# A change to a kernel

A Trainium2 kernel in raw Bass for eight cores. Each change is traced through the code before it is run; then its result is given, and at the end why.

## The inputs

From the reference program:

~~~python
D_MODEL = 2048
BATCH = 1
SEQ = 128
DEPTH = 1
DEC_BATCH = 1
DEC_SEQ = 512
PAST_LEN = 128
GRID_W = 64
D_A = 1024
H_B = 32
HEAD_DIM = 64
D_B = H_B * HEAD_DIM
LORA_W = 96
LORA_A = 96
LORA_G = 256
N_DIR = 2
PEER_HEADS = 8
N_KEYS = 128
N_EXPERTS = N_KEYS * N_KEYS
D_KEY = 256
HALF_KEY = D_KEY // 2
PEER_TOPK = 16
TOKEN_BLOCK = 128
RMS_EPS = 1e-6
GN_EPS = 64e-5
IN_WIDTHS = (D_A, D_A, D_A, D_B, D_B, D_B, LORA_W, LORA_W, LORA_A, LORA_A, LORA_G, D_MODEL, D_MODEL)
D_IN = 3 * D_A + 3 * D_B + 2 * LORA_W + 2 * LORA_A + LORA_G + 2 * D_MODEL
kernel_name = "hybrid_conv_rwkv7_peer_prefix_dit"
_drawn_inputs = setup_inputs
def setup_inputs(seed: int = 0) -> dict:
    key = jax.random.key(seed)
    ks = iter(jax.random.split(key, 32))
    nrm = lambda shape, s: jax.random.normal(next(ks), shape, jnp.float32) * s
    L = DEPTH
    return {
        "x_prompt": nrm((BATCH, SEQ, D_MODEL), 1.0),
        "x_sample": nrm((DEC_BATCH, DEC_SEQ, D_MODEL), 1.0),
        "state_rwkv": nrm((DEC_BATCH, L, N_DIR, H_B, HEAD_DIM, HEAD_DIM), 0.5),
        "c": nrm((DEC_BATCH, D_MODEL), 1.0),
        "c_ctx": nrm((D_MODEL,), 1.0),
        "w_ada": nrm((L, D_MODEL, 6 * D_MODEL), 0.5 * D_MODEL ** -0.5),
        "b_ada": nrm((L, 6 * D_MODEL), 0.01),
        "norm1_g": 1.0 + nrm((L, D_MODEL), 0.1),
        "norm2_g": 1.0 + nrm((L, D_MODEL), 0.1),
        "w_in": nrm((L, D_MODEL, D_IN), D_MODEL ** -0.5),
        "conv_w": nrm((L, 3, D_A), 0.5),
        "w_out_a": nrm((L, D_A, D_MODEL), D_A ** -0.5),
        "w0": nrm((L, N_DIR, D_B), 1.0),
        "w_up": nrm((L, N_DIR, LORA_W, D_B), 0.5 * LORA_W ** -0.5),
        "a0": nrm((L, N_DIR, D_B), 0.1),
        "a_up": nrm((L, N_DIR, LORA_A, D_B), 0.5 * LORA_A ** -0.5),
        "g_up": nrm((L, LORA_G, D_B), LORA_G ** -0.5),
        "k_k": 0.85 + nrm((L, D_B), 0.05),
        "k_a": 1.0 + nrm((L, D_B), 0.05),
        "r_k": nrm((L, H_B, HEAD_DIM), 0.1),
        "ln_g": 1.0 + nrm((L, D_B), 0.1),
        "ln_b": nrm((L, D_B), 0.01),
        "w_o": nrm((L, D_B, D_MODEL), D_B ** -0.5),
        "w_mix": nrm((L, D_MODEL, D_MODEL), D_MODEL ** -0.5),
        "w_q": nrm((L, D_MODEL, PEER_HEADS * D_KEY), D_MODEL ** -0.5),
        "sub_keys": nrm((L, 2, PEER_HEADS, N_KEYS, HALF_KEY), HALF_KEY ** -0.5),
        "u_tab": nrm((L, N_EXPERTS, D_MODEL), D_MODEL ** -0.5),
        "v_tab": nrm((L, N_EXPERTS, D_MODEL), 0.5),
        "final_g": 1.0 + nrm((D_MODEL,), 0.1),
    }
def setup_inputs(seed=0):
    import zlib
    import numpy as np
    out = dict(_drawn_inputs(seed))
    spreads = {}
    factors = {'state_rwkv': 8.0, 'b_ada': 2.871, 'k_k': 26.677, 'ln_g': 4.888, 'ln_b': 47.477}
    for name, (base, spread) in spreads.items():
        noise = np.random.default_rng([zlib.crc32(name.encode()), seed]).standard_normal(out[name].shape)
        drawn = base * np.exp(spread * noise) if base else spread * noise
        out[name] = __import__('jax').numpy.asarray(drawn.astype(out[name].dtype))
    for name, factor in factors.items():
        out[name] = (out[name] * factor).astype(out[name].dtype)
    return out
~~~

## The kernel

This version passes the check below. Parts that the changes do not touch are left out, as marked.

~~~python
from contextlib import ExitStack
import numpy as np
import concourse.bass as bass
from concourse import mybir
F32 = mybir.dt.float32
F32R = mybir.dt.float32r
U32 = mybir.dt.uint32
ALU = mybir.AluOpType
ACT = mybir.ActivationFunctionType
AX = mybir.AxisListType
P = 128
N_CORES = 8
D = 2048
KT = D // P
# ... lines 15 to 23 left out
PEER_HEADS = 8
N_KEYS = 128
TOPK = 16
UK = 8
MOD_EARLY, MOD_PE = 2 * KT, 12
WIDE = P
# ... lines 30 to 33 left out
NO = OWN_S + OWN_P
# ... lines 35 to 54 left out
def halves(ap):
    return ap.rearrange("p (a n) -> p a n", a=2)
# ... lines 57 to 63 left out
        self.hi_done = nc.alloc_semaphore(name + "_hi_done")
        self.lo_done = nc.alloc_semaphore(name + "_lo_done")
        self.used = nc.alloc_semaphore(name + "_used")
    def load(self, sync, r, slot):
        if r:
            sync.wait_ge(self.lo_done, 2 * r + slot - 1)
        sync.dma_start(self.raw[:, slot, :], self.dram[2 * self.order[r] + slot]).then_inc(self.loaded[slot], 16)
# ... lines 71 to 97 left out
    CHUNK, PARTS, PART_SLOTS, ROW_SLOTS, W_SLOTS = 512, 4, 3, 3, 2
# ... lines 99 to 111 left out
        sb = lambda name, *shape, dt=F32: ctx.enter_context(nc.sbuf_tensor("fr_" + name, [P, *shape], dt))
        sem = lambda name: nc.alloc_semaphore("fr_" + name)
        ada, prod, sq = scratch
        rows = sb("rows", ROW_SLOTS, D)
        cond, sig, padded, ident, ones = sb("cond", KT, 2), sb("sig", KT, 2), sb("padded", KT, P), sb("ident", P), sb("ones", P)
# ... lines 117 to 127 left out
        small_loaded, sig_done, zeroed, cond_done = (sem(n) for n in ("small", "sig", "zeroed", "cond_done"))
# ... lines 129 to 133 left out
        part_done, copied, turned, tile_done = (sem(n) for n in ("part_done", "copied", "turned", "tile"))
        gain_done, amp_done, shift_done = (sem(n) for n in ("gain_done", "amp", "shift"))
        chunk_added = sem("chunk_added")
        affine, hi_done, lo_done, used = (sem(n) for n in ("affine", "hi", "lo", "used"))
# ... lines 138 to 140 left out
        block = ctx.enter_context(nc.Block())
# ... lines 142 to 296 left out
        def _(pool):
            def split_weights(u):
                pool.wait_ge(w_hi_done, u + 1)
                if u >= W_SLOTS:
                    pool.wait_ge(used, 2 * (u - W_SLOTS + 1))
                pool.tensor_tensor(packed(w_lo, u), raw_of(u), packed(w_hi, u).bitcast(F32), ALU.subtract
                                   ).then_inc(w_lo_done, 1)
            for u in range(N_W):
                split_weights(u)
# ... lines 306 to 388 left out
    bank, first, end = kind[-1]
# ... lines 390 to 394 left out
def project(nc, io, name, dram, tiles, x_hi, x_lo, order, late=None, mi=None):
    with ExitStack() as ctx:
        sem = lambda n: nc.alloc_semaphore(name + n)
        ws = WeightStream(nc, ctx, name + "_w", dram, order)
# ... lines 399 to 411 left out
        block = ctx.enter_context(nc.Block())
# ... lines 413 to 426 left out
            def _(pool):
                mi.load_constants(pool, io)
                for s in range(2):
                    pool.wait_ge(stored[s], 16 * 3 * PAIRS // 2)
                mi.load_first_group(pool, io)
                pool.wait_ge(mi.group_loaded, 16 * 5 * PAIRS)
        @block.tensor
        def _(pe):
            for r in range(N):
                if r >= 2:
                    pe.wait_ge(copied, r - 1)
                for slot in range(2):
                    ws.products(pe, r, slot, ps[:, r % 2], x_hi, x_lo, tiles[r][1])
# ... lines 440 to 517 left out
        sb = lambda name, *shape: ctx.enter_context(nc.sbuf_tensor("r_" + name, [P, *shape], F32))
        self.masks, self.causal = sb("masks", LEVELS_DONE + 1, TOK), sb("causal", 2, TOK)
        self.ident, self.eye64 = sb("ident", P), sb("eye64", TOK)
# ... lines 521 to 526 left out
        self.const_loaded, self.low_done, self.made = (nc.alloc_semaphore("mi_" + n) for n in ("const", "low", "made"))
        self.group_loaded = nc.alloc_semaphore("mi_group")
    def load_constants(self, pool, io):
        half = lambda f: slice(f * TOK, (f + 1) * TOK)
        const = lambda dst, src: pool.dma_start(dst, src).then_inc(self.const_loaded, 16)
        const(self.kv[:, 0], io["dirs"])
        const(self.low[:].rearrange("p k d t -> p (k d) t"), io["lora"].rearrange("n p t -> p n t"))
        for dst, src in ((self.ident, "ident"), (self.head_ones, "r_head_ones"), (self.par, "r_par"), (self.ends, "ends"),
                         (self.stays, "stays")):
# ... lines 536 to 555 left out
        for part in (self.sel_own[0:TOK], self.sel_c[TOK:P, 0], self.sel_c[0:TOK, 1]):
# ... lines 557 to 568 left out
        def sb(name, *shape, dt=F32):
            return ctx.enter_context(nc.sbuf_tensor("r_" + name, [P, *shape], dt))
        sem = lambda name: nc.alloc_semaphore("r_" + name)
        masks, causal, ident, eye64, lm, head_ones, par = mi.masks, mi.causal, mi.ident, mi.eye64, mi.lm, mi.head_ones, mi.par
# ... lines 573 to 579 left out
        tok = sb("tok", NS, 5, W)
# ... lines 581 to 591 left out
        bank = ctx.enter_context(nc.psum_tensor("r_bank", [P, 6, 512], F32))
# ... lines 593 to 608 left out
        block = ctx.enter_context(nc.Block())
        after = lambda names, i, name: len(names) * i + names.index(name) + 1
# ... lines 611 to 615 left out
        half = lambda f: slice(f * TOK, (f + 1) * TOK)
        cols = lambda c: slice(c * TOK, (c + 1) * TOK)
# ... lines 618 to 622 left out
        both = lambda t: t.rearrange("p (a n) -> p a n", a=2)
# ... lines 624 to 1260 left out
        def _(pool):
            pool.wait_ge(ready, READY)
            for k in range(2):
                prepare_pool(pool, k, 0)
            for i in range(N_GROUPS):
                inverse_pool(pool, i, lambda k: prepare_pool(pool, k, i + 1) if i + 1 < N_GROUPS else None)
# ... lines 1267 to 1304 left out
def finish_rwkv(nc, io, gd, y):
    PIECES = ((0, 6), (6, 12), (12, 16))
    with ExitStack() as ctx:
        sb = lambda s, *shape: ctx.enter_context(nc.sbuf_tensor("f_" + s, [P, *shape], F32))
        sem = lambda s: nc.alloc_semaphore("f_" + s)
        own = sb("own", N_GROUPS, PAIRS, 2, NO)
        head_mean, gain, shift, g_up = sb("head_mean", P), sb("gain", NJ), sb("shift", NJ), sb("g_up", 2, D)
# ... lines 1312 to 1314 left out
        loaded, summed, centred, squared, square_sums, rooted, gate_done, step, log_done = (
            sem(n) for n in ("loaded", "summed", "centred", "squared", "square_sums", "rooted", "gate", "step", "log"))
        block = ctx.enter_context(nc.Block())
# ... lines 1318 to 1322 left out
        def _(sync):
            sync.dma_start(own[:], io["own_out"].rearrange("g p a s t -> p g a s t")).then_inc(loaded, 16)
            for dst, src in ((head_mean, "head_mean"), (gain, "ln_g"), (shift, "ln_b"), (g_up, "g_up"), (eps, "eps")):
                sync.dma_start(dst[:], io[src]).then_inc(loaded, 16)
        @block.gpsimd
        def _(pool):
            pool.memset(y[:, :, NO:], 0.0)
# ... lines 1330 to 1370 left out
class WeightRing:
    SLOTS = 4
    def __init__(self, nc, ctx, dram):
# ... lines 1374 to 1376 left out
        self.used = nc.alloc_semaphore("own_w_used")
        self.first = self.end = self.issued = 0
    def stage(self, count):
        self.first, self.end = self.end, self.end + count
        return self
    def load(self, sync):
        for u in range(self.issued, min(self.end + self.SLOTS, self.count)):
            if u >= self.SLOTS:
                sync.wait_ge(self.used, u - self.SLOTS + 1)
            sync.dma_start(self.raw[:, u % self.SLOTS, :], self.dram[u]).then_inc(self.loaded[u % self.SLOTS], 16)
            self.issued = u + 1
    def wait_used(self, eng, n):
        eng.wait_ge(self.used, self.first + n)
    def product(self, pe, r, out, x, n, first=0, tiles=KT):
        u = self.first + r
        pe.wait_ge(self.loaded[u % self.SLOTS], 16 * (u // self.SLOTS + 1))
        for k in range(tiles):
            w = self.raw[:, u % self.SLOTS, (first + k) * P:(first + k + 1) * P]
            last = pe.matmul(out, w, x[:, k, 0:n], start=(k == 0), stop=(k == tiles - 1))
        return last
def norm_own(nc, io, name, x, n, groups, gain, scale, shift, out, x_dram=None, out_dram=None, stored=None, ws=None):
    QUARTERS, KQ = 4, KT // 4
    with ExitStack() as ctx:
        sb = lambda s, *shape: ctx.enter_context(nc.sbuf_tensor(name + s, [P, *shape], F32))
        sem = lambda s: nc.alloc_semaphore(name + s)
# ... lines 1402 to 1405 left out
        amp_done, rooted, rstd_done, step = sem("amp_done"), sem("rooted"), sem("rstd_done"), sem("step")
        block = ctx.enter_context(nc.Block())
        STEPS = 1 + (2 * len(groups) if scale is not None else 1)
# ... lines 1409 to 1433 left out
        def _(pe):
            pe.wait_ge(loaded, 48)
            for q in range(QUARTERS):
                pe.wait_ge(squared, q + 1)
                for k in range(KQ):
                    last = pe.matmul(ps[:, 0:n], ones[:], sq[:, q % 2, k, :], start=(q == 0 and k == 0),
                                     stop=(q == QUARTERS - 1 and k == KQ - 1))
                last.then_inc(summed, 1)
# ... lines 1442 to 1468 left out
def conv_own(nc, io, ws, h, z_out):
    with ExitStack() as ctx:
        sb = lambda s, *shape: ctx.enter_context(nc.sbuf_tensor("a_" + s, [P, *shape], F32))
        sem = lambda s: nc.alloc_semaphore("a_" + s)
# ... lines 1473 to 1478 left out
        block = ctx.enter_context(nc.Block())
# ... lines 1480 to 1491 left out
        STEPS = 8
        @block.gpsimd
        def _(pool):
            pool.memset(z_out[:, :, NO:], 0.0)
        @block.sync
        def _(sync):
            sync.dma_start(taps[:], io["conv_w"]).then_inc(consts_loaded, 16)
            sync.dma_start(edges[:], io["edges"]).then_inc(consts_loaded, 16)
            ws.load(sync)
        @block.tensor
        def _(pe):
            for j in range(ZT):
                for s in range(3):
                    if j >= 2:
                        pe.wait_ge(*((c_copied, j - 1), (z_done, 2 * (j - 1)), (conv_done, STEPS * (j - 1)))[s])
                    n = WIDE if s == 2 else max(width(j), WIDE)
                    ws.product(pe, 3 * j + s, ps[:, j % 2, s, 0:n], h, n).then_inc(ws.used, 1)
        @block.scalar
        def _(act):
            for j in range(ZT):
                ws.wait_used(act, 3 * j + 1)
                if j >= 2:
                    act.wait_ge(z_done, 2 * (j - 1))
                act.activation(c[:, j % 2, 0:width(j)], ps[:, j % 2, 0, 0:width(j)], ACT.Copy).then_inc(c_copied, 1)
# ... lines 1516 to 1536 left out
def gates_own(nc, io, ws, h, z, gated_a, gate_b, gd):
    UNITS = 5
    with ExitStack() as ctx:
        sem = lambda s: nc.alloc_semaphore("g_" + s)
        ws.stage(UNITS * KT // 2 + 2)
        sig = ctx.enter_context(nc.sbuf_tensor("g_sig", [P, 2, NO], F32))
        ps = ctx.enter_context(nc.psum_tensor("g_ps", [P, 2, 3, 512], F32))
        sig_done, gated = sem("sig"), sem("gated")
        block = ctx.enter_context(nc.Block())
        @block.sync
        def _(sync):
            ws.load(sync)
        @block.tensor
        def _(pe):
            for i in range(KT // 2):
# ... lines 1552 to 1556 left out
                for s in range(2):
                    if i:
                        pe.wait_ge(sig_done, 4 * (i - 1) + 2 * (s + 1))
                    for e in (1, 2):
                        ws.product(pe, UNITS * i + 2 * s + e, ps[:, s, e, 0:WIDE], h, WIDE).then_inc(ws.used, 1)
            pe.wait_ge(sig_done, 2 * KT)
            for e in range(2):
                ws.product(pe, UNITS * KT // 2 + e, ps[:, e, 1, 0:WIDE], h, WIDE).then_inc(ws.used, 1)
# ... lines 1565 to 1577 left out
        def _(dve):
            for n in range(KT):
                s = n % 2
                dve.wait_ge(sig_done, 2 * n + 1)
                dve.tensor_tensor(gated_a[:, n, :], sig[:, s, :], ps[:, s, 0, 0:NO], ALU.mult).then_inc(gated, 1)
def merge_own(nc, io, ws, y, gated_a, gate_b, merged):
    with ExitStack() as ctx:
        sem = lambda s: nc.alloc_semaphore("mg_" + s)
# ... lines 1586 to 1588 left out
        block = ctx.enter_context(nc.Block())
        @block.gpsimd
        def _(pool):
            pool.memset(merged[:, :, NO:], 0.0)
        @block.sync
        def _(sync):
            ws.load(sync)
        @block.tensor
        def _(pe):
            for n in range(KT):
                if n >= 2:
                    pe.wait_ge(gated, n - 1)
                ws.product(pe, n, ps[:, n % 2, 0:WIDE], y, WIDE).then_inc(ws.used, 1)
        @block.vector
        def _(dve):
            for n in range(KT):
                ws.wait_used(dve, n + 1)
                dve.tensor_tensor(merged[:, n, 0:NO], gate_b[:, n, :], ps[:, n % 2, 0:NO], ALU.mult).then_inc(gated, 1)
                dve.wait_ge(gated, n + 1)
                dve.tensor_tensor(merged[:, n, 0:NO], merged[:, n, 0:NO], gated_a[:, n, :], ALU.add).then_inc(summed, 1)
def mix_own(nc, io, ws, merged, gate1, x1):
    with ExitStack() as ctx:
        sem = lambda s: nc.alloc_semaphore("mx_" + s)
# ... lines 1612 to 1614 left out
        block = ctx.enter_context(nc.Block())
        @block.sync
        def _(sync):
            sync.dma_start(x1, io["x_ext"][:, :, 0:NO]).then_inc(x_loaded, 16)
            ws.load(sync)
        @block.tensor
        def _(pe):
            for n in range(KT):
                if n >= 2:
                    pe.wait_ge(added, 2 * (n - 1))
                ws.product(pe, n, ps[:, n % 2, 0:WIDE], merged, WIDE).then_inc(ws.used, 1)
        @block.vector
        def _(dve):
            dve.wait_ge(x_loaded, 16)
            for n in range(KT):
                ws.wait_used(dve, n + 1)
# ... lines 1631 to 1801 stand in the diff
            sem(n) for n in ("spread", "scored", "gelu", "zeroed", "weighed", "out_done", "out_copied", "out_turned", "added"))
# ... lines 1803 to 1817 stand in the diff
                                        ).then_inc(u_loaded[s], 16)
                if t >= SLOTS:
                    pool.wait_ge(out_done, t - SLOTS + 1)
                pool.indirect_dma_start(v[:, s, :], None, io["v_tab"], bass.IndirectOffsetOnAxis(ids[:, t:t + 1], 0)
# ... lines 1822 to 1835 stand in the diff
                    if t == 0:
# ... lines 1837 to 1842 stand in the diff
                        pe.matmul(place, pick_one[:, t % 2, :], h_hi[:, col], start=True, stop=False)
                        last = pe.matmul(place, pick_one[:, t % 2, :], h_lo[:, col], start=False, stop=True)
                    last.then_inc(spread, 1)
# ... lines 1846 to 1866 stand in the diff
                    last = pe.transpose(turned_back(a, b)[:, (k - a) * NO:(k - a + 1) * NO], out_rows[:, k * P:(k + 1) * P],
                                        ident[0:NO, 0:NO])
# ... lines 1869 to 1912 stand in the diff
                    if half or t:
# ... lines 1914 to 1924 stand in the diff
                    dve.tensor_tensor(out[:, a:b, t0:t1], turned_back(a, b).rearrange("p (k t) -> p k t", t=NO)[:, :, t0:t1],
                                      gate2[:, a:b, col:col + 1].to_broadcast((P, b - a, t1 - t0)), ALU.mult).then_inc(added, 1)
            dve.wait_ge(added, 2 * len(PIECES))
            dve.tensor_tensor(x1, x1, out[:], ALU.add).then_inc(added, 1)
def phase(build_phase, nc, *args, **kwargs):
    with nc.cleanup_on_exit():
        build_phase(nc, *args, **kwargs)
def program(nc, io):
    y_stored, state_stored = nc.alloc_semaphore("y_stored"), nc.alloc_semaphore("state_stored")
    with ExitStack() as outer:
        keep = lambda n, *shape: outer.enter_context(nc.sbuf_tensor(n, [P, *shape], F32))
        mod = keep("mod", 6 * KT, 2)
        tiles = lambda q: mod[:, q * KT:(q + 1) * KT, :]
        shift1, scale1, gate1, shift2, scale2, gate2 = (tiles(q) for q in range(6))
        with ExitStack() as mixer:
            with ExitStack() as shared:
                scratch = [shared.enter_context(nc.sbuf_tensor("fr_" + n, [P, *shape], F32))
# ... lines 1942 to 1945 left out
            h_hi = ctx.enter_context(nc.sbuf_tensor("h_hi", [P, KT, NT], F32R))
            with nc.sbuf_tensor("x_in", [P, KT, NT], F32) as x:
                pass
            h_lo = ctx.enter_context(nc.sbuf_tensor("h_lo", [P, KT, NT], F32R))
# ... lines 1950 to 1953 left out
            phase(project, nc, io, "kvr", io["w_kvr"], [kvr[n] for n in order], h_hi, h_lo, order, late=(mod, cond_rows), mi=mi)
            ctx.close()
            phase(rwkv, nc, io, mi, state_stored)
        ws = WeightRing(nc, outer, io["w_own"])
        x1 = keep("x1", KT, NO)
        gated_a, gate_b = keep("gated_a", KT, NO), keep("gate_b", KT, NO)
        gd = keep("gd", 2, NO)
        with nc.sbuf_tensor("h_own", [P, KT, NE], F32) as h_own, nc.sbuf_tensor("z_own", [P, ZT, WIDE], F32) as z_own:
            with nc.sbuf_tensor("x_ext", [P, KT, NE], F32) as x_ext:
                phase(norm_own, nc, io, "n0_", x_ext[:], NE, EXT_GROUPS, io["norm1_g"], scale1, shift1, h_own[:],
                      x_dram=io["x_ext"], ws=ws)
            phase(conv_own, nc, io, ws, h_own, z_own)
            phase(gates_own, nc, io, ws, h_own, z_own, gated_a, gate_b, gd)
        with nc.sbuf_tensor("y_own", [P, KT, WIDE], F32) as y_own, nc.sbuf_tensor("merged", [P, KT, WIDE], F32) as merged:
            phase(finish_rwkv, nc, io, gd, y_own)
            phase(merge_own, nc, io, ws, y_own, gated_a, gate_b, merged)
            phase(mix_own, nc, io, ws, merged, gate1, x1[:])
# ... lines 1971 to 1978 stand in the diff
def column_tiles(w, k=P):
    K, N = w.shape
    return w.reshape(K // P, P, N // k, k).transpose(2, 1, 0, 3)
def units(t):
    n, p, k, m = t.shape
    return t.reshape(n, p, k // UK, UK * m).transpose(0, 2, 1, 3).reshape(-1, P, UK * P)
# ... lines 1985 to 1988 left out
def by_core(x_prompt, x_sample, core, inputs):
    prompt, sample = x_prompt[0], x_sample[0]
    s, p = core * OWN_S, core * OWN_P
    before, after = max(p - 1, 0), min(p + OWN_P, T_PROMPT - 1)
# ... lines 1993 to 1995 left out
    first, last = float(core > 0), float(core < N_CORES - 1)
# ... lines 1997 to 2004 left out
    natural, turned = np.eye(OWN_S), np.eye(OWN_S)[::-1]
# ... lines 2006 to 2015 left out
def layout(x_prompt, x_sample, state_rwkv, c, c_ctx, w_ada, b_ada, norm1_g, norm2_g, w_in, conv_w,
# ... lines 2017 to 2021 left out
    pe_part, rows = w_ada[0][:, :MOD_PE * P], w_ada[0][:, MOD_PE * P:]
# ... lines 2023 to 2028 left out
    part = [w[:, a:b] for a, b in zip(cuts[:-1], cuts[1:])]
# ... lines 2030 to 2057 left out
    f["iota"] = np.tile(np.arange(P, dtype=np.float32), (P, 1))
# ... lines 2059 to 2069 left out
    io = {n: nc.dram_tensor("in_" + n, a.shape, mybir.dt.from_np(a.dtype), kind="ExternalInput").ap()
          for n, a in {**shared, **own[0]}.items()}
    for n, shape in SCRATCH.items():
        io[n] = nc.dram_tensor("s_" + n, shape, F32, kind="Internal").ap()
    for n, shape in OUTPUTS.items():
        io[n] = nc.dram_tensor("out_" + n, shape, F32, kind="ExternalOutput").ap()
# ... lines 2076 to 2083 left out
~~~

## The check

Each version is built for the chip and then run in the instruction-level simulator with its race detector on. The run must end, and the outputs must be finite and agree with the reference within bounds. A version can fail by a data race, a semaphore race, a deadlock, NaN or inf, wrong values, a read of memory that it has not written, or a refusal by the build. The simulator fills memory that was never written with NaN and refuses most reads of bytes that still belong to an earlier tile.

## Change 1, to the kernel above

~~~diff
--- before.py
+++ after.py
@@ -1631,171 +1631,50 @@
                 for col, t0, t1 in OWN_GROUPS:
                     dve.scalar_tensor_tensor(x1[:, n, t0:t1], ps[:, n % 2, t0:t1], gate1[:, n, col:col + 1],
                                              x1[:, n, t0:t1], ALU.mult, ALU.add).then_inc(added, 1)
-def top_experts(nc, io, ws, h2, picks):
-    H = PEER_HEADS
+GROUPS_OF_HEADS, TURN_AT, EXP_AT = 2, 14, {5: 0, 8: 1, 11: 2, 13: 3}
+def select_experts(nc, io, ws, h2, picks, x1, gate2):
+    H, G = PEER_HEADS, GROUPS_OF_HEADS
     LOWEST = -3.4e38
-    NB = 1
+    SLOTS = 4
+    HALF_D = D // 2
+    HG = H // G
+    NPK = P // G
+    NR = NO // G
+    STEPS = G * NR
     with ExitStack() as ctx:
         tok = lambda n, *shape, dt=F32: ctx.enter_context(nc.sbuf_tensor("t_" + n, [NO, *shape], dt))
-        sem = lambda n: nc.alloc_semaphore("t_" + n)
-        ws.stage(2 * H)
-        keys = ctx.enter_context(nc.sbuf_tensor("t_keys", [P, 2 * H, N_KEYS], F32))
-        q = ctx.enter_context(nc.sbuf_tensor("t_q", [P, 2, NO], F32))
-        iota, scores, rest = tok("iota", TOPK), tok("scores", 2, NB, N_KEYS), tok("rest", NB, N_KEYS)
-        val, idx, idx_f = tok("val", 2, NB, TOPK), tok("idx", 2, NB, TOPK, dt=U32), tok("idx_f", 2, NB, TOPK)
-        cand, cand_rest = tok("cand", NB, TOPK * TOPK), tok("cand_rest", NB, TOPK * TOPK)
-        top, pos = tok("top", NB, TOPK), tok("pos", NB, TOPK, dt=U32)
-        ab, ab_f = tok("ab", 2, NB, TOPK, dt=U32), tok("ab_f", 2, NB, TOPK)
-        chosen = tok("chosen", 2, NB * TOPK, TOPK)
-        carrier = tok("carrier", TOPK)
-        res, total = tok("res", 3, NB, TOPK), tok("total", NB)
-        q_ps = ctx.enter_context(nc.psum_tensor("t_q_ps", [P, 2, 512], F32))
-        s_ps = ctx.enter_context(nc.psum_tensor("t_s_ps", [P, 2, 512], F32))
-        const_loaded, q_copied, scored, s_copied, ranked = (
-            sem("const"), sem("q_copied"), sem("scored"), sem("s_copied"), sem("ranked"))
-        step, shifted, exp_done, widened = sem("step"), sem("shifted"), sem("exp"), sem("widened")
-        block = ctx.enter_context(nc.Block())
-        @block.gpsimd
-        def _(pool):
-            pool.memset(h2[:, :, NO:], 0.0).then_inc(widened, 1)
-        @block.sync
-        def _(sync):
-            sync.dma_start(keys[:], io["sub_keys"]).then_inc(const_loaded, 16)
-            sync.dma_start(iota[:], io["iota"][0:NO, 0:TOPK]).then_inc(const_loaded, 16)
-            ws.load(sync)
-        @block.tensor
-        def _(pe):
-            pe.wait_ge(const_loaded, 32)
-            pe.wait_ge(widened, 1)
-            def scores_of(r):
-                pe.wait_ge(q_copied, r + 1)
-                if r >= 2:
-                    pe.wait_ge(s_copied, r - 1)
-                pe.matmul(s_ps[0:NO, r % 2, 0:N_KEYS], q[:, r % 2, :], keys[:, r, :], start=True, stop=True
-                          ).then_inc(scored, 1)
-            for r in range(2 * H):
-                if r >= 2:
-                    pe.wait_ge(q_copied, r - 1)
-                ws.product(pe, r, q_ps[:, r % 2, 0:WIDE], h2, WIDE).then_inc(ws.used, 1)
-                if r >= 1:
-                    scores_of(r - 1)
-            scores_of(2 * H - 1)
-        def exp_of(act, i):
-            act.wait_ge(shifted, i + 1)
-            act.activation(res[:, 2], top[:], ACT.Exp).then_inc(exp_done, 1)
-        @block.scalar
-        def _(act):
-            for r in range(2 * H):
-                half = r % 2
-                ws.wait_used(act, r + 1)
-                if r >= 2:
-                    act.wait_ge(scored, r - 1)
-                act.activation(q[:, half, :], q_ps[:, half, 0:NO], ACT.Copy).then_inc(q_copied, 1)
-                act.wait_ge(scored, r + 1)
-                if r >= 2:
-                    act.wait_ge(ranked, r - 1)
-                act.activation(scores[:, half, 0], s_ps[0:NO, half, 0:N_KEYS], ACT.Copy).then_inc(s_copied, 1)
-                if r % 2 and r >= 3:
-                    exp_of(act, r // 2 - 1)
-            exp_of(act, H - 1)
-        @block.vector
-        def _(dve):
-            STEPS = 20
-            def body(i):
-                done, used = [0], [0]
-                def wait_apart(semaphore, value):
-                    dve.wait_ge(semaphore, value)
-                    dve.tensor_copy(carrier[:, used[0]:used[0] + 1], iota[:, 0:1])
-                    used[0] += 1
-                def after_steps():
-                    wait_apart(step, STEPS * i + done[0])
-                def finish(instruction):
-                    done[0] += 1
-                    instruction.then_inc(step, 1)
-                def rank(v, n, src, left):
-                    for b in range(NB):
-                        last = dve.max(v[:, b, 0:8], src[:, b, :])
-                    finish(last)
-                    after_steps()
-                    for b in range(NB):
-                        dve.max_index(n[:, b, 0:8], v[:, b, 0:8], src[:, b, :])
-                    for b in range(NB):
-                        last = dve.match_replace(left[:, b, :], v[:, b, 0:8], src[:, b, :], LOWEST)
-                    finish(last)
-                    after_steps()
-                    for b in range(NB):
-                        last = dve.max(v[:, b, 8:16], left[:, b, :])
-                    finish(last)
-                    after_steps()
-                    for b in range(NB):
-                        last = dve.max_index(n[:, b, 8:16], v[:, b, 8:16], left[:, b, :])
-                    return last
-                for half in range(2):
-                    wait_apart(s_copied, 2 * i + half + 1)
-                    rank(val[:, half], idx[:, half], scores[:, half], rest).then_inc(ranked, 1)
-                dve.wait_ge(ranked, 2 * i + 2)
-                grid = (NO, NB, TOPK, TOPK)
-                pairs = lambda t: t.rearrange("p b (x y) -> p b x y", x=TOPK)
-                finish(dve.tensor_tensor(pairs(cand[:]), val[:, 0, :, :, None].to_broadcast(grid),
-                                         val[:, 1, :, None, :].to_broadcast(grid), ALU.add))
-                after_steps()
-                finish(rank(top, pos, cand, cand_rest))
-                dve.wait_ge(step, STEPS * i + done[0])
-                dve.tensor_scalar(ab[:, 0], pos[:], 4, None, ALU.logical_shift_right)
-                finish(dve.tensor_scalar(ab[:, 1], pos[:], TOPK - 1, None, ALU.bitwise_and))
-                finish(dve.tensor_tensor(cand[:, :, 0:TOPK], top[:], top[:, :, 0:1].to_broadcast((NO, NB, TOPK)),
-                                         ALU.subtract))
-                dve.tensor_copy(idx_f[:], idx[:])
-                dve.wait_ge(step, STEPS * i + done[0])
-                dve.tensor_copy(top[:], cand[:, :, 0:TOPK]).then_inc(shifted, 1)
-                finish(dve.tensor_copy(ab_f[:], ab[:]))
-                dve.wait_ge(step, STEPS * i + done[0])
-                flat = (NO, NB * TOPK, TOPK)
-                for n in range(2):
-                    last = dve.tensor_tensor(chosen[:, n], iota[:, None, :].to_broadcast(flat),
-                                             ab_f[:, n].rearrange("p b k -> p (b k)")[:, :, None].to_broadcast(flat),
-                                             ALU.is_equal)
-                finish(last)
-                dve.wait_ge(step, STEPS * i + done[0])
-                for n in range(2):
-                    view = chosen[:, n].rearrange("p (b k) m -> p b k m", b=NB)
-                    last = dve.tensor_tensor(view, view, idx_f[:, n, :, None, :].to_broadcast(grid), ALU.mult)
-                finish(last)
-                dve.wait_ge(step, STEPS * i + done[0])
-                dve.tensor_reduce(res[:, 0:2].rearrange("p n b k -> p (n b k)"),
-                                  chosen[:].rearrange("p n s m -> p (n s) m"), AX.X, ALU.add)
-                dve.wait_ge(exp_done, i + 1)
-                finish(dve.tensor_reduce(total[:], res[:, 2], AX.X, ALU.add))
-                dve.wait_ge(step, STEPS * i + done[0])
-                finish(dve.reciprocal(total[:], total[:]))
-                dve.wait_ge(step, STEPS * i + done[0])
-                finish(dve.tensor_tensor(res[:, 2], res[:, 2], total[:, :, None].to_broadcast((NO, NB, TOPK)), ALU.mult))
-                dve.wait_ge(step, STEPS * i + done[0])
-                finish(dve.tensor_copy(picks[:, :, i, :], res[:].rearrange("p n b k -> p (n b) k")))
-                assert done[0] == STEPS, done
-            dve.wait_ge(const_loaded, 32)
-            for i in range(0, H):
-                body(i)
-def experts_own(nc, io, h2, picks, x1, gate2):
-    SLOTS = 4
-    HALF_D = D // 2
-    with ExitStack() as ctx:
         sb = lambda s, *shape, dt=F32: ctx.enter_context(nc.sbuf_tensor("e_" + s, [P, *shape], dt))
         sem = lambda s: nc.alloc_semaphore("e_" + s)
-        ident = sb("ident", P)
-        ids_f = ctx.enter_context(nc.sbuf_tensor("e_ids_f", [NO, P], F32))
-        ids, weights = sb("ids", NO, dt=U32), sb("weights", NO)
+        ws.stage(2 * H)
+        keys, q, ident = sb("keys", 2 * H, N_KEYS), sb("q", 2, NO), sb("ident", P)
+        iota, scores, rest = tok("iota", TOPK), tok("scores", 2 * H, N_KEYS), tok("rest", N_KEYS)
+        val, idx, idx_f = tok("val", 2, TOPK), tok("idx", 2, TOPK, dt=U32), tok("idx_f", 2, TOPK)
+        cand, cand_rest = tok("cand", TOPK * TOPK), tok("cand_rest", TOPK * TOPK)
+        top, pos, shift = tok("top", TOPK), tok("pos", TOPK, dt=U32), tok("shift", TOPK)
+        ab, ab_f = tok("ab", 2, TOPK, dt=U32), tok("ab_f", 2, TOPK)
+        chosen, place = tok("chosen", 2, TOPK, TOPK), tok("place", 2, TOPK)
+        soft, total, carrier = tok("soft", 2, TOPK), tok("total", 1), tok("carrier", TOPK)
+        ids_f = tok("ids_f", G, NPK)
+        ids, weights = sb("ids", STEPS, dt=U32), sb("weights", STEPS, G)
         h_hi, h_lo, pick_one = sb("h_hi", D, dt=F32R), sb("h_lo", D, dt=F32R), sb("pick_one", 2, P, dt=F32R)
         u, v = sb("u", SLOTS, D), sb("v", SLOTS, D)
         prod = sb("prod", HALF_D)
-        score, hidden = sb("score", NO, 2), sb("hidden", NO)
-        act_out = sb("act", 2, 2 * NO - 1)
-        out_rows = ctx.enter_context(nc.sbuf_tensor("e_out_rows", [NO, D], F32))
+        score, hidden = sb("score", STEPS, 2), sb("hidden", STEPS)
+        CENTRE = NR - 1
+        act_out = sb("act", 2, NO + NR - 1)
+        out_rows = tok("out_rows", D)
         out = sb("out", KT, NO)
         h_ps = ctx.enter_context(nc.psum_tensor("e_h_ps", [P, 2, HALF_D], F32))
         o_ps = ctx.enter_context(nc.psum_tensor("e_o_ps", [P, 4, 512], F32))
-        const_loaded, ids_done, turned, ids_ready, weights_ready = (
-            sem("const"), sem("ids"), sem("turned"), sem("ids_ready"), sem("weights_ready"))
+        q_ps = lambda r: h_ps[:, 0, (r % 2) * 512:(r % 2) * 512 + WIDE]
+        s_ps = h_ps[0:NO, 1, 0:N_KEYS]
+        turned_at = lambda g: 512 if g == 0 else 0
+        ids_ps = lambda g: h_ps[:, 1, turned_at(g):turned_at(g) + NR]
+        weights_ps = lambda g: h_ps[:, 1, turned_at(g) + NR:turned_at(g) + 2 * NR]
+        const_loaded, ident_loaded, q_copied, scored_keys, s_copied = (
+            sem(n) for n in ("const", "ident_loaded", "q_copied", "scored_keys", "s_copied"))
+        step, shifted, exp_done, widened, normed = (sem(n) for n in ("step", "shifted", "exp", "widened", "normed"))
+        turned, ids_ready, weights_ready = (sem(n) for n in ("turned", "ids_ready", "weights_ready"))
         h_turned, hi_done, lo_done, one_ready = sem("h_turned"), sem("hi"), sem("lo"), sem("one_ready")
         u_loaded, v_loaded = ([sem(f"{t}_loaded{s}") for s in range(SLOTS)] for t in "uv")
         spread, scored, gelu_done, zeroed, weighed, out_done, out_copied, out_turned, added = (
@@ -1803,15 +1682,25 @@
         block = ctx.enter_context(nc.Block())
         PIECES = ((0, 6), (6, 12), (12, 16))
         turned_back = lambda a, b: h_ps[:].rearrange("p a n -> p (a n)")[:, a // 6 * 512:a // 6 * 512 + (b - a) * NO]
+        PARTS = 5
+        part_at = lambda t: (HG + t // PARTS, t % PARTS) if t < (H - HG) * PARTS else None
+        ids_at = lambda t: (t + 1) // (HG * PARTS) if t < (H - HG) * PARTS and (t + 1) % (HG * PARTS) == 0 else None
+        assert all(ids_at(g * HG * PARTS - 1) == g and g * HG * PARTS - 1 < g * NR - SLOTS for g in range(1, G))
         @block.sync
         def _(sync):
-            sync.dma_start(ident[:], io["ident"]).then_inc(const_loaded, 16)
+            sync.dma_start(keys[:], io["sub_keys"]).then_inc(const_loaded, 16)
+            sync.dma_start(iota[:], io["iota"][0:NO, 0:TOPK]).then_inc(const_loaded, 16)
+            sync.dma_start(ident[:], io["ident"]).then_inc(ident_loaded, 16)
+            ws.load(sync)
         @block.gpsimd
         def _(pool):
+            pool.memset(h2[:, :, NO:], 0.0).then_inc(widened, 1)
+            pool.memset(weights[:], 0.0).then_inc(zeroed, 1)
             pool.memset(act_out[:], 0.0).then_inc(zeroed, 1)
-            pool.wait_ge(ids_ready, 1)
-            for t in range(NO):
+            for t in range(STEPS):
                 s = t % SLOTS
+                if t % NR == 0:
+                    pool.wait_ge(ids_ready, t // NR + 1)
                 if t >= SLOTS:
                     pool.wait_ge(scored, 2 * (t - SLOTS + 1))
                 pool.indirect_dma_start(u[:, s, :], None, io["u_tab"], bass.IndirectOffsetOnAxis(ids[:, t:t + 1], 0)
@@ -1822,14 +1711,39 @@
                                         ).then_inc(v_loaded[s], 16)
         @block.tensor
         def _(pe):
-            pe.wait_ge(const_loaded, 16)
-            pe.wait_ge(ids_done, 2)
-            pe.transpose(o_ps[:, 0, 0:NO], ids_f[:], ident[0:NO, 0:NO])
-            pe.transpose(o_ps[:, 1, 0:NO], picks[:, 2].rearrange("p h k -> p (h k)"), ident[0:NO, 0:NO]
-                         ).then_inc(turned, 1)
-            for k in range(KT):
-                last = pe.transpose(h_ps[:, k // 8, (k % 8) * P:(k % 8 + 1) * P], h2[:, k, :], ident[:])
-            last.then_inc(h_turned, 1)
+            pe.wait_ge(const_loaded, 32)
+            pe.wait_ge(widened, 1)
+            def scores_of(r):
+                pe.wait_ge(q_copied, r + 1)
+                if r >= 1:
+                    pe.wait_ge(s_copied, r)
+                pe.matmul(s_ps, q[:, r % 2, :], keys[:, r, :], start=True, stop=True).then_inc(scored_keys, 1)
+            def turn_picks(g):
+                pe.wait_ge(normed, (g + 1) * HG)
+                flat = picks[:, 2, g * HG:(g + 1) * HG, :].rearrange("p h k -> p (h k)")
+                for j in range(G):
+                    rows = slice(j * NPK, (j + 1) * NPK)
+                    of_token = ident[0:NO, j * NR:(j + 1) * NR]
+                    pe.matmul(ids_ps(g)[rows, :], ids_f[:, g, :], of_token, start=True, stop=True)
+                    last = pe.matmul(weights_ps(g)[rows, :], flat, of_token, start=True, stop=True)
+                last.then_inc(turned, 1)
+            for r in range(2 * H):
+                if r >= 2:
+                    pe.wait_ge(q_copied, r - 1)
+                ws.product(pe, r, q_ps(r), h2, WIDE).then_inc(ws.used, 1)
+                if r >= 1:
+                    scores_of(r - 1)
+                if r == 3:
+                    pe.wait_ge(ident_loaded, 16)
+                    for k in range(KT):
+                        last = pe.transpose(o_ps[:, k // 4, (k % 4) * P:(k % 4 + 1) * P], h2[:, k, :], ident[:])
+                    last.then_inc(h_turned, 1)
+                if r == TURN_AT:
+                    turn_picks(0)
+            scores_of(2 * H - 1)
+            pe.wait_ge(s_copied, 2 * H)
+            pe.wait_ge(ids_ready, 1)
+            pe.wait_ge(weights_ready, 1)
             def spread_h(t):
                 pe.wait_ge(one_ready, t + 1)
                 for half in range(2):
@@ -1837,6 +1751,11 @@
                         pe.wait_ge(lo_done, 2)
                     else:
                         pe.wait_ge(scored, 2 * t - 1 + half)
+                    if half and t and ids_at(t - 1):
+                        g = ids_at(t - 1)
+                        turn_picks(g)
+                        pe.wait_ge(ids_ready, g + 1)
+                        pe.wait_ge(weights_ready, g + 1)
                     for c in range(2):
                         col = slice(half * HALF_D + c * 512, half * HALF_D + (c + 1) * 512)
                         place = h_ps[:, half, c * 512:(c + 1) * 512]
@@ -1846,21 +1765,19 @@
             def combine(t):
                 pe.wait_ge(v_loaded[t % SLOTS], 16 * (t // SLOTS + 1))
                 pe.wait_ge(weighed, t + 1)
-                if t == 0:
-                    pe.wait_ge(ids_ready, 1)
-                    pe.wait_ge(weights_ready, 1)
+                first = CENTRE - t % NR
                 for c in range(4):
-                    last = pe.matmul(o_ps[0:NO, c, :], act_out[:, t % 2, NO - 1 - t:2 * NO - 1 - t],
-                                     v[:, t % SLOTS, c * 512:(c + 1) * 512], start=(t == 0), stop=(t == NO - 1))
+                    last = pe.matmul(o_ps[0:NO, c, :], act_out[:, t % 2, first:first + NO],
+                                     v[:, t % SLOTS, c * 512:(c + 1) * 512], start=(t == 0), stop=(t == STEPS - 1))
                 last.then_inc(out_done, 1)
             spread_h(0)
-            for t in range(NO):
-                if t + 1 < NO:
+            for t in range(STEPS):
+                if t + 1 < STEPS:
                     spread_h(t + 1)
                 if t >= 1:
                     combine(t - 1)
-            combine(NO - 1)
-            pe.wait_ge(scored, 2 * NO)
+            combine(STEPS - 1)
+            pe.wait_ge(scored, 2 * STEPS)
             for n, (a, b) in enumerate(PIECES):
                 pe.wait_ge(out_copied, min(2 * n + 2, 4))
                 for k in range(a, b):
@@ -1869,44 +1786,151 @@
                 last.then_inc(out_turned, 1)
         @block.scalar
         def _(act):
-            act.wait_ge(turned, 1)
-            act.activation(weights[:], o_ps[:, 1, 0:NO], ACT.Copy).then_inc(weights_ready, 1)
-            act.wait_ge(h_turned, 1)
-            for half in range(2):
-                act.activation(h_hi[:, half * HALF_D:(half + 1) * HALF_D], h_ps[:, half, :], ACT.Copy).then_inc(hi_done, 1)
-            for t in range(NO):
+            def exp_of(i):
+                act.wait_ge(shifted, i + 1)
+                if i >= 2:
+                    act.wait_ge(normed, i - 1)
+                act.activation(soft[:, i % 2], shift[:], ACT.Exp).then_inc(exp_done, 1)
+            def take_weights(g):
+                act.wait_ge(turned, g + 1)
+                act.wait_ge(zeroed, 1)
+                for j in range(G):
+                    rows = slice(j * NPK, (j + 1) * NPK)
+                    last = act.activation(weights[rows, g * NR:(g + 1) * NR, j], weights_ps(g)[rows, :], ACT.Copy)
+                last.then_inc(weights_ready, 1)
+            for r in range(2 * H):
+                ws.wait_used(act, r + 1)
+                if r >= 2:
+                    act.wait_ge(scored_keys, r - 1)
+                act.activation(q[:, r % 2, :], q_ps(r)[:, 0:NO], ACT.Copy).then_inc(q_copied, 1)
+                act.wait_ge(scored_keys, r + 1)
+                act.activation(scores[:, r], s_ps, ACT.Copy).then_inc(s_copied, 1)
+                if r == 4:
+                    act.wait_ge(h_turned, 1)
+                    for half in range(2):
+                        act.activation(halves(h_hi[:, half * HALF_D:(half + 1) * HALF_D]),
+                                       o_ps[:, 2 * half:2 * half + 2, :], ACT.Copy).then_inc(hi_done, 1)
+                if r in EXP_AT:
+                    exp_of(EXP_AT[r])
+                if r == TURN_AT:
+                    take_weights(0)
+            for t in range(STEPS):
                 act.wait_ge(scored, 2 * t + 2)
                 act.activation(hidden[:, t:t + 1], score[:, t, 0:1], ACT.Gelu_apprx_tanh, bias=score[:, t, 1:2]
                                ).then_inc(gelu_done, 1)
-            act.wait_ge(out_done, NO)
+                if part_at(t) and part_at(t)[1] == 3:
+                    exp_of(part_at(t)[0])
+                if ids_at(t):
+                    take_weights(ids_at(t))
+            act.wait_ge(out_done, STEPS)
             for c in range(4):
                 act.activation(out_rows[:, c * 512:(c + 1) * 512], o_ps[0:NO, c, :], ACT.Copy).then_inc(out_copied, 1)
         @block.vector
         def _(dve):
-            flat = lambda n: picks[:, n].rearrange("p h k -> p (h k)")
-            dve.tensor_scalar(ids_f[:], flat(0), float(N_KEYS), None, ALU.mult).then_inc(ids_done, 1)
-            dve.wait_ge(ids_done, 1)
-            dve.tensor_tensor(ids_f[:], ids_f[:], flat(1), ALU.add).then_inc(ids_done, 1)
-            dve.wait_ge(turned, 1)
-            dve.tensor_copy(ids[:], o_ps[:, 0, 0:NO]).then_inc(ids_ready, 1)
+            done = [0]
+            used = [0]
+            def wait_apart(semaphore, value):
+                dve.wait_ge(semaphore, value)
+                dve.tensor_copy(carrier[:, used[0] % TOPK:used[0] % TOPK + 1], iota[:, 0:1])
+                used[0] += 1
+            def finish(instruction):
+                done[0] += 1
+                instruction.then_inc(step, 1)
+            def rank(v, n, src, left):
+                finish(dve.max(v[:, 0:8], src))
+                wait_apart(step, done[0])
+                dve.max_index(n[:, 0:8], v[:, 0:8], src)
+                finish(dve.match_replace(left[:], v[:, 0:8], src, LOWEST))
+                wait_apart(step, done[0])
+                finish(dve.max(v[:, 8:16], left[:]))
+                wait_apart(step, done[0])
+                finish(dve.max_index(n[:, 8:16], v[:, 8:16], left[:]))
+            def rank_keys(i, half):
+                wait_apart(s_copied, 2 * i + half + 1)
+                rank(val[:, half], idx[:, half], scores[:, 2 * i + half], rest)
+            grid = (NO, TOPK, TOPK)
+            pairs = lambda t: t[:].rearrange("p (x y) -> p x y", x=TOPK)
+            def rank_pairs(i):
+                dve.wait_ge(step, done[0])
+                finish(dve.tensor_tensor(pairs(cand), val[:, 0, :, None].to_broadcast(grid),
+                                         val[:, 1, None, :].to_broadcast(grid), ALU.add))
+                wait_apart(step, done[0])
+                rank(top, pos, cand[:], cand_rest)
+            def places_of(i):
+                dve.wait_ge(step, done[0])
+                if i >= 1:
+                    dve.wait_ge(exp_done, i)
+                dve.tensor_tensor(shift[:], top[:], top[:, 0:1].to_broadcast((NO, TOPK)), ALU.subtract).then_inc(shifted, 1)
+                dve.tensor_scalar(ab[:, 0], pos[:], 4, None, ALU.logical_shift_right)
+                dve.tensor_copy(idx_f[:], idx[:])
+                finish(dve.tensor_scalar(ab[:, 1], pos[:], TOPK - 1, None, ALU.bitwise_and))
+                dve.wait_ge(step, done[0])
+                finish(dve.tensor_copy(ab_f[:], ab[:]))
+                dve.wait_ge(step, done[0])
+                for n in range(2):
+                    last = dve.tensor_tensor(chosen[:, n], iota[:, None, :].to_broadcast(grid),
+                                             ab_f[:, n, :, None].to_broadcast(grid), ALU.is_equal)
+                finish(last)
+                dve.wait_ge(step, done[0])
+                for n in range(2):
+                    last = dve.tensor_tensor(chosen[:, n], chosen[:, n], idx_f[:, n, None, :].to_broadcast(grid), ALU.mult)
+                finish(last)
+            def settle(i):
+                dve.wait_ge(step, done[0])
+                finish(dve.tensor_reduce(place[:].rearrange("p n k -> p (n k)"),
+                                         chosen[:].rearrange("p n s m -> p (n s) m"), AX.X, ALU.add))
+                dve.wait_ge(exp_done, i + 1)
+                finish(dve.tensor_reduce(total[:], soft[:, i % 2], AX.X, ALU.add))
+                dve.wait_ge(step, done[0])
+                finish(dve.reciprocal(total[:], total[:]))
+                dve.wait_ge(step, done[0] - 1)
+                finish(dve.tensor_copy(picks[:, 0:2, i, :], place[:]))
+                dve.wait_ge(step, done[0] - 1)
+                finish(dve.tensor_tensor(picks[:, 2, i, :], soft[:, i % 2], total[:].to_broadcast((NO, TOPK)), ALU.mult))
+                dve.wait_ge(step, done[0])
+                instruction = dve.scalar_tensor_tensor(ids_f[:, i // HG, i % HG * TOPK:(i % HG + 1) * TOPK], picks[:, 0, i, :],
+                                                       float(N_KEYS), picks[:, 1, i, :], ALU.mult, ALU.add)
+                instruction.then_inc(normed, 1)
+            def part_of(i, part):
+                if part < 2:
+                    rank_keys(i, part)
+                elif part == 2:
+                    rank_pairs(i)
+                elif part == 3:
+                    places_of(i)
+                else:
+                    settle(i)
+            def take_ids(g):
+                dve.wait_ge(turned, g + 1)
+                dve.tensor_copy(ids[:, g * NR:(g + 1) * NR], ids_ps(g)).then_inc(ids_ready, 1)
+            dve.wait_ge(const_loaded, 32)
+            for i in range(HG):
+                for part in range(PARTS):
+                    part_of(i, part)
+            take_ids(0)
             for half in range(2):
                 dve.wait_ge(hi_done, half + 1)
                 cols = slice(half * HALF_D, (half + 1) * HALF_D)
-                dve.tensor_tensor(h_lo[:, cols], h_ps[:, half, :], h_hi[:, cols].bitcast(F32), ALU.subtract
-                                  ).then_inc(lo_done, 1)
-            dve.wait_ge(const_loaded, 16)
-            dve.wait_ge(weights_ready, 1)
-            dve.wait_ge(zeroed, 1)
+                dve.tensor_tensor(halves(h_lo[:, cols]), o_ps[:, 2 * half:2 * half + 2, :],
+                                  halves(h_hi[:, cols].bitcast(F32)), ALU.subtract).then_inc(lo_done, 1)
+            dve.wait_ge(ident_loaded, 16)
+            dve.wait_ge(zeroed, 2)
             def make_one(t):
-                dve.tensor_copy(pick_one[:, t % 2, :], ident[:, t:t + 1].to_broadcast((P, P))).then_inc(one_ready, 1)
+                r = t % NR
+                of_step = ident[:, r:r + (G - 1) * NR + 1:NR]
+                dve.tensor_copy(pick_one[:, t % 2, :].rearrange("p (j n) -> p j n", j=G),
+                                of_step[:, :, None].to_broadcast((P, G, NPK))).then_inc(one_ready, 1)
             def weigh(t):
                 dve.wait_ge(gelu_done, t + 1)
+                if t % NR == 0:
+                    dve.wait_ge(weights_ready, t // NR + 1)
                 if t >= 2:
                     dve.wait_ge(out_done, t - 1)
-                dve.tensor_tensor(act_out[:, t % 2, NO - 1:NO], hidden[:, t:t + 1], weights[:, t:t + 1], ALU.mult).then_inc(weighed, 1)
+                dve.tensor_tensor(act_out[:, t % 2, CENTRE:CENTRE + (G - 1) * NR + 1:NR], hidden[:, t:t + 1].to_broadcast((P, G)),
+                                  weights[:, t, :], ALU.mult).then_inc(weighed, 1)
             make_one(0)
             make_one(1)
-            for t in range(NO):
+            for t in range(STEPS):
                 dve.wait_ge(u_loaded[t % SLOTS], 16 * (t // SLOTS + 1))
                 for half in range(2):
                     dve.wait_ge(spread, 2 * t + 1 + half)
@@ -1914,11 +1938,15 @@
                         dve.wait_ge(scored, 2 * t + half)
                     dve.tensor_tensor_reduce(prod[:], u[:, t % SLOTS, half * HALF_D:(half + 1) * HALF_D], h_ps[:, half, :],
                                              1.0, 0.0, ALU.mult, ALU.add, score[:, t, half:half + 1]).then_inc(scored, 1)
-                if t + 2 < NO:
+                if t + 2 < STEPS:
                     make_one(t + 2)
                 if t >= 1:
                     weigh(t - 1)
-            weigh(NO - 1)
+                if part_at(t):
+                    part_of(*part_at(t))
+                if ids_at(t):
+                    take_ids(ids_at(t))
+            weigh(STEPS - 1)
             for n, (a, b) in enumerate(PIECES):
                 dve.wait_ge(out_turned, n + 1)
                 for col, t0, t1 in OWN_GROUPS:
@@ -1971,8 +1999,7 @@
         with (nc.sbuf_tensor("h2", [P, KT, WIDE], F32) as h2,
               nc.sbuf_tensor("picks", [NO, 3, PEER_HEADS, TOPK], F32) as picks):
             phase(norm_own, nc, io, "n2_", x1[:], NO, OWN_GROUPS, io["norm2_g"], scale2, shift2, h2[:, :, 0:NO])
-            phase(top_experts, nc, io, ws, h2, picks)
-            phase(experts_own, nc, io, h2, picks, x1[:], gate2)
+            phase(select_experts, nc, io, ws, h2, picks, x1[:], gate2)
         with nc.sbuf_tensor("y_out", [P, KT, NO], F32) as y_out:
             phase(norm_own, nc, io, "nf_", x1[:], NO, OWN_GROUPS, io["final_g"], None, None, y_out[:],
                   out_dram=io["y"], stored=y_stored)
~~~

### Trace

1. The diff, hunk by hunk.
   - `top_experts` and `experts_own` merge into `select_experts`. `scores` keeps all 16 rows, and new tiles `shift`, `place`, `soft` and `ids_f` appear. `q_ps`, `s_ps`, `ids_ps` and `weights_ps` become views of `h_ps`.
   - New helpers `part_at` and `ids_at`, and new semaphores `ident_loaded`, `scored_keys` and `normed`.
   - Sync and Pool: keys and iota are counted on `const_loaded`, `zeroed` now rises twice, and Pool waits on `ids_ready` once per group.
   - PE: `turn_picks`, transposes of `h2` at r=3 into `o_ps`, and a window of `act_out` that starts at `CENTRE - t % NR`.
   - ACT: `exp_of` and `take_weights` placed by tables.
   - DVE: each head is cut into five parts. Heads 4 to 7 run inside the step loop, followed by `take_ids(1)`.
   - Caller: one phase in place of two.

2. Numbers. The own columns are 64 sample plus 16 prompt tokens, so `NO` = 80. Then HG = 4, NPK = 64, NR = 40, STEPS = 80. `ids_at(19)` = 20//20 = 1 and 19 < 36, so the assert holds.

3. Space. The new phase's tiles add to about 127,100 bytes per partition (`u` and `v` 65,536, `h_hi` and `h_lo` 16,384, `keys` 8,192, `scores` 8,192, `out_rows` 8,192, the rest smaller). The visible outer tiles, with a ring of four 8 KiB slots, give about 59,300. The sum of 186,400 is well under 208 KiB. PSUM is 4 + 4 banks, which is exactly eight.

4. Is the step arithmetic right? `ids_ps(g)[rows]` at block j is `ids_f[token 40j+n, g, m]`. `of_step = ident[:, r:r+41:40]` picks columns r and r+40, spread over two blocks of 64. `act_out` is 119 wide; columns 39 and 79 are written, and the window starting at 39−r puts them at rows r and r+40. At r=0 the window ends at 119. The other half of each `weights` pair stays zero from the memset. The values agree.

5. First stage, PE against ACT. `q_ps(r)` alternates h_ps banks 0 and 1, and `s_ps` is bank 2. PE at r=1 waits `q_copied` 1 for `scores_of(0)`. At r=14, `scores_of(13)` needs `q_copied` 14 and `s_copied` 13, both available before ACT finishes r=13. ACT then runs `exp_of(3)`, and DVE's `settle(3)` brings `normed` to 4, so `turn_picks(0)` proceeds. ACT's r=14 score copy needs `scores_of(14)`, issued at r=15 after the turn, and nothing in the turn waits for it. No cycle.

6. Exp order. `exp_of(2)` waits `normed` 1, which protects `soft[:, 0]`. `places_of(i)` waits `exp_done` i before rewriting `shift`. In the loop, `exp_of(4)` follows gelu 3 and DVE's part 3 comes at t=3 after `weigh(2)`, which of the gelus needs only gelu 2. At t=18, head 7 fits the same pattern.

7. DVE chains. In `rank`, each result is waited on through `step` before its reader, and the last `max_index` is covered by the next wait. In `settle`, `done[0] - 1` before the `picks` copy covers `place`; the second one covers the reciprocal; the full wait precedes `ids_f`. Carrier columns recur only after sixteen waits. The Trainium skill's VectorE page says the drain makes no same-engine read-after-write safe, and here semaphores stand between them.

8. Are `h_lo` and the accumulator ordered? ACT fills `h_hi` at r=4 after `h_turned`. DVE subtracts after each `hi_done`, and PE's first spread waits `lo_done` 2, so `combine(0)` cannot overwrite `o_ps` early.

9. Pool. `weights` and `act_out` are memset in order on one queue; ACT waits `zeroed` 1, DVE 2. Gathers 40 to 79 wait `ids_ready` 2. Slot reuse keeps the `scored` and `out_done` waits.

10. Middle of the loop. PE at `spread_h(20)`, half 1, waits `scored` 40, then `normed` 8, and writes `ids_ps(1)` at `h_ps[:, 1, 0:40]` and `weights_ps(1)` at 40:80. DVE reaches `settle(7)` at t=19, raises `normed` to 8 and waits `turned` 2. PE then waits `ids_ready` 2 and `weights_ready` 2 before overwriting. No deadlock.

11. Do the two readers of the turned picks share a bank? `ids_ps(0)` is columns 512:552 of half 1 and `weights_ps(0)` is 552:592, both in h_ps bank 3. `ids_ps(1)` and `weights_ps(1)` both lie in bank 2. DVE does `dve.wait_ge(turned, g + 1)` and copies all 128 partitions of `ids_ps(g)`. ACT does `act.wait_ge(turned, g + 1)` and reads both 64-partition blocks of `weights_ps(g)`. ACT never waits for `ids_ready`, and DVE waits for `weights_ready` only after its own copy.

12. For g=1 the meeting is close. ACT, after gelu 19, sits at `turned` 2; DVE, after `settle(7)`, sits at the same value; one PE increment releases both. The skill's PSUM page says a ScalarE read and a VectorE read of one bank and quadrant at once raise a collision, reads against reads included, even at disjoint columns. The removed code had ids in `o_ps[:, 0]` and weights in `o_ps[:, 1]`, separate banks. For g=0 the ACT read comes later, after the r=14 score copy, but nothing orders it either.

13. The tail is sound: `out_copied`, `turned_back` after `scored` 160, and the last add after `added` 6.

14. Weighing. Arithmetic, semaphores, space and liveness close. The one open place is the unordered ACT and DVE read of one PSUM bank after `turned`, nearly simultaneous at g=1. Both accesses are reads of different columns, so a detector that looks only for writes would let it through; that keeps the odds of a pass considerable. By the bank rule, the forecast is a bank conflict.

Verdict before the run: it fails with a data race (chance of passing: 50 in 100).

### Result

The version failed with a data race.

~~~text
PsumBankConflict: PSUM bank conflict (core 0): Activation READ(e_h_ps) and the earlier DVE READ(e_h_ps) both use PSUM bank 3, partitions 0-31, and nothing orders them: the earlier instruction is DVE instruction #1671 and engine Activation is only synchronized with DVE instructions through #1670.
Prior Instruction I-25564 : DVE TensorCopy wait:S[e_turned]>=1 out=[dt.uint32@e_ids_set:[[80, 128], [1, 40]]] in=[dt.float32@e_h_ps_set+1536:[[2048, 128], [1, 40]]]  update:S[e_ids_ready]++1
Current Instruction I-25105 : ACT Activation wait:S[e_zeroed]>=1 out=[dt.float32@e_weights_set:[[160, 64], [2, 40]]] in=[dt.float32@e_h_ps_set+1576:[[2048, 64], [1, 40]], 0, 1, 0] func=ActivationFunctionType.Copy 
~~~

## Trying a fix

Steps 11 and 12 found this. The message shows the g=0 case: DVE's `e_h_ps` read at +1536 and Activation's at +1576, both in bank 3. `take_weights` needs a wait on `ids_ready`; placed there, it covers g=1 in bank 2 too.

~~~diff
--- before.py
+++ after.py
@@ -1794,4 +1794,5 @@
             def take_weights(g):
                 act.wait_ge(turned, g + 1)
+                act.wait_ge(ids_ready, g + 1)
                 act.wait_ge(zeroed, 1)
                 for j in range(G):
~~~

The count `ids_ready` g+1 rises when the DVE copy completes, so ACT's read follows it for both groups. `take_ids(g)` needs only `turned` and DVE's earlier work: `exp_of(3)` precedes `take_weights(0)`, and `exp_of(7)` and gelu 19 precede `take_weights(1)`, so no cycle forms. PE already holds its next write to these banks for `weights_ready`. No memory is added. The remaining risk is a later fault that the stop at `take_weights(0)` hid. Chance of passing: 86 in 100.

The patched version passed the check.

The run confirms that ordering ACT's read after DVE's clears the conflict and that no later fault that the check can see stood behind it; the patched version was not run on a chip. The patch cures the fault. It gives up the overlap of `take_ids` and `take_weights` within each group. The kept `turned` wait in `take_weights` is now redundant, since DVE raises `ids_ready` only after its own `turned` wait.

## Why change 1 failed

The rule is the one on the skill's PSUM page: two engines may not use one bank and quadrant at once, reads against reads included. Before the change, `experts_own` turned the ids into `o_ps[:, 0]` and the weights into `o_ps[:, 1]`, separate banks, so no order was needed. The page's measured overlapping reads gave error 1004 and mostly wrong data, so a run on a chip would be at risk of both whenever these two overlap.

The trace in hindsight. The forecast was right; step 11 decided it, naming `ids_ps(0)` and `weights_ps(0)` in bank 3 with no order between the readers.

False: step 1 lists `ids_f` among the new tiles. The removed `experts_own` already had one, of shape `[NO, P]`; the change reshapes it to one block per group. The forecast does not rest on this.

Step 5 holds: ACT gives `q_copied` 14 in trip 13 and `s_copied` 13 in trip 12, and it finishes trip 13 only after `scores_of(13)`. The patched version ran to the end.

Step 12 expected the close meeting at group 1; the message reports group 0, whose lack of order the step also states. Step 14's doubt, that a detector might look only for writes, is settled: two reads are reported.

Steps 2 and 3 rest partly on left-out constants. `NO` = 80 and `NR` = 40 agree with the message; the space total stays unconfirmed as a number, though both versions were built.

To carry over. When a change packs two results into a single PSUM bank, check that any two engines that access the same quadrant of it are ordered against each other; disjoint columns and read-only access do not remove the bank conflict.
